# A change to a kernel

A Trainium2 kernel in Tile. Each change is traced through the code before it is run; then its result is given, and at the end why.

## The inputs

From the reference program:

~~~python
D_MODEL = 1024
BATCH = 1
SEQ = 2048
DEPTH = 2
N_MIXERS = 2
RMS_EPS = 1e-6
LN_EPS = 1e-5
CHUNK = 128
A_WIDTH = 2 * D_MODEL
A_GROUPS = 8
A_GROUP_DIM = A_WIDTH // A_GROUPS
B_WIDTH = 3 * D_MODEL // 2
B_HEADS = 12
B_HEAD_DIM = B_WIDTH // B_HEADS
CONV_WIDTH = 4
RG_C = 8.0
N_A_LAYERS = (DEPTH + 1) // 2
N_B_LAYERS = DEPTH // 2
kernel_name = "hybrid_sgu_rglru_trunk"
_drawn_inputs = setup_inputs
def setup_inputs(seed: int = 0) -> dict:
    key = jax.random.key(seed)
    ks = jax.random.split(key, 20)
    f32 = jnp.float32
    x = jax.random.normal(ks[0], (BATCH, SEQ, D_MODEL), f32)
    norm_w = 1.0 + 0.05 * jax.random.normal(ks[1], (DEPTH, D_MODEL), f32)
    a_w_in = jax.random.normal(ks[2], (N_A_LAYERS, D_MODEL, 3 * A_WIDTH), f32) * D_MODEL ** -0.5
    a_ln_w = 1.0 + 0.05 * jax.random.normal(ks[3], (N_A_LAYERS, A_WIDTH), f32)
    a_ln_b = 0.02 * jax.random.normal(ks[4], (N_A_LAYERS, A_WIDTH), f32)
    a_w_s = jax.random.normal(ks[5], (N_A_LAYERS, A_GROUPS, CHUNK, CHUNK), f32) * CHUNK ** -0.5
    a_b_s = 1.0 + 0.05 * jax.random.normal(ks[6], (N_A_LAYERS, A_GROUPS, CHUNK), f32)
    a_w_out = jax.random.normal(ks[7], (N_A_LAYERS, A_WIDTH, D_MODEL), f32) * A_WIDTH ** -0.5
    b_w_in = jax.random.normal(ks[8], (N_B_LAYERS, D_MODEL, 2 * B_WIDTH), f32) * D_MODEL ** -0.5
    b_conv_w = jax.random.normal(ks[9], (N_B_LAYERS, CONV_WIDTH, B_WIDTH), f32) * CONV_WIDTH ** -0.5
    b_conv_b = 0.02 * jax.random.normal(ks[10], (N_B_LAYERS, B_WIDTH), f32)
    b_gate_a_w = jax.random.normal(ks[11], (N_B_LAYERS, B_HEADS, B_HEAD_DIM, B_HEAD_DIM), f32) * B_HEAD_DIM ** -0.5
    b_gate_a_b = 0.02 * jax.random.normal(ks[12], (N_B_LAYERS, B_WIDTH), f32)
    b_gate_x_w = jax.random.normal(ks[13], (N_B_LAYERS, B_HEADS, B_HEAD_DIM, B_HEAD_DIM), f32) * B_HEAD_DIM ** -0.5
    b_gate_x_b = 0.02 * jax.random.normal(ks[14], (N_B_LAYERS, B_WIDTH), f32)
    a_c = jax.random.uniform(ks[15], (N_B_LAYERS, B_WIDTH), f32, minval=0.9, maxval=0.999)
    a0 = a_c ** (1.0 / RG_C)
    b_lambda = jnp.log(a0) - jnp.log1p(-a0)
    b_w_out = jax.random.normal(ks[16], (N_B_LAYERS, B_WIDTH, D_MODEL), f32) * B_WIDTH ** -0.5
    norm_f_w = 1.0 + 0.05 * jax.random.normal(ks[17], (D_MODEL,), f32)
    return {
        "x": x, "norm_w": norm_w,
        "a_w_in": a_w_in, "a_ln_w": a_ln_w, "a_ln_b": a_ln_b,
        "a_w_s": a_w_s, "a_b_s": a_b_s, "a_w_out": a_w_out,
        "b_w_in": b_w_in, "b_conv_w": b_conv_w, "b_conv_b": b_conv_b,
        "b_gate_a_w": b_gate_a_w, "b_gate_a_b": b_gate_a_b,
        "b_gate_x_w": b_gate_x_w, "b_gate_x_b": b_gate_x_b,
        "b_lambda": b_lambda, "b_w_out": b_w_out,
        "norm_f_w": norm_f_w,
    }
def setup_inputs(seed=0):
    import zlib
    import numpy as np
    out = dict(_drawn_inputs(seed))
    spreads = {}
    factors = {'a_ln_w': 4.599,
     'a_ln_b': 22.41,
     'a_b_s': 2.999,
     'b_gate_a_b': 55.233,
     'b_gate_x_b': 27.137}
    for name, (base, spread) in spreads.items():
        noise = np.random.default_rng([zlib.crc32(name.encode()), seed]).standard_normal(out[name].shape)
        drawn = base * np.exp(spread * noise) if base else spread * noise
        out[name] = __import__('jax').numpy.asarray(drawn.astype(out[name].dtype))
    for name, factor in factors.items():
        out[name] = (out[name] * factor).astype(out[name].dtype)
    return out
~~~

## The kernel

This version passes the check below. Parts that the changes do not touch are left out, as marked.

~~~python
from contextlib import ExitStack
import numpy as np
import concourse.bass as bass
import concourse.tile as tile
from concourse import mybir
from concourse._compat import with_exitstack
F32 = mybir.dt.float32
F32R = mybir.dt.float32r
AF = mybir.ActivationFunctionType
ALU = mybir.AluOpType
P = 128
D = 1024
S = 2048
AW = 2048
BW = 1536
NH = 12
T = 512
TB = 2 * T
NB = S // TB
RMS_EPS = 1e-6
LN_EPS = 1e-5
C_NA, C_NB, C_NF = 0, 8, 16
C_LNW, C_LNB = 24, 40
C_CW, C_CB = 56, 104
C_GA, C_GX, C_LAM = 116, 128, 140
# ... lines 26 to 37 stand in the diff
    wops = ctx.enter_context(tc.tile_pool(name="wops", bufs=8))
    raws = ctx.enter_context(tc.tile_pool(name="raws", bufs=4))
    smp = ctx.enter_context(tc.tile_pool(name="smp", bufs=2))
    work = ctx.enter_context(tc.tile_pool(name="work", bufs=12))
    pjp = ctx.enter_context(tc.tile_pool(name="pjp", bufs=3, space=bass.MemoryType.PSUM))
    pbp = ctx.enter_context(tc.tile_pool(name="pbp", bufs=2, space=bass.MemoryType.PSUM))
    def pj(name):
        return pjp.tile([P, 2, T], F32, tag="pj", name=name)
    def pb(name):
        return pbp.tile([P, T], F32, tag="pb", name=name)
    def wk(name):
        return work.tile([P, 1032], F32, tag="wk", name=name)[:, :TB].rearrange(
            "p (a t) -> p a t", a=2
        )
    def sm(name, tag="sm"):
        return smp.tile([P, T], F32, tag=tag, name=name)
    def split(dst, src):
        nc.scalar.copy(dst[:, 0], src)
        nc.vector.tensor_tensor(dst[:, 1], src, dst[:, 0].bitcast(F32), ALU.subtract)
    saved = {}
    made = []
    def wop(name):
        return wops.tile([P, 2, T], F32R, tag="wop", name=name)
    def prep_v(i, c):
        st = {}
        def load(k):
            def f():
                st[k] = raws.tile([P, 2, T], F32, tag="raw", name=f"rv{i}_{c}_{k}")
                nc.sync.dma_start(
                    st[k], WV[c * 8 + 2 * k : c * 8 + 2 * k + 2].rearrange("k p t -> p k t")
                )
            return f
        def make(kt):
            def f():
                t = wop(f"wv{i}_{c}_{kt}")
                split(t, st[kt // 2][:, kt % 2, :])
                return t
            return f
        return [((i, "v", c, kt), make(kt), load(kt // 2) if kt % 2 == 0 else None)
                for kt in range(8)]
# ... lines 78 to 84 stand in the diff
                nc.sync.dma_start(st[h], WI[m, h])
        def make(p):
            def f():
                lf, rt = st[0], st[1]
                if p == 1:
# ... lines 90 to 109 stand in the diff
                    saved[m, p] = tc.dram_tile([P, 2, T], F32, name=f"keep{m}_{p}")
                    nc.sync.dma_start(saved[m, p], t.bitcast(F32))
# ... lines 112 to 125 stand in the diff
            st[0] = raws.tile([P, 2, T], F32, tag="raw", name=f"rg{i}_{b}")
            nc.sync.dma_start(st[0][:, 0], WG[b])
        def make():
            t = wop(f"wg{i}_{b}")
            split(t, st[0][:, 0])
            return t
        return [((i, "g", b), make, load)]
    def woven(items, more={}):
        out, prev = [], None
        for k, it in enumerate([*items, None]):
            o = {key[2]: (key, f, load) for key, f, load in it} if it else {}
            for p in (1, -4, 5, -3, 6, 2, 7):
                if p > 0 and it:
                    out.append(o[p])
                if p < 0 and prev:
                    out.append(prev[-p])
                out += more.get((k, p), [])
            prev = o
# ... lines 144 to 150 stand in the diff
        for c in range(4):
            units = prep_v(i, c)
            if i == 0 and c > 0:
                more = ahead.pop(0) + ahead.pop(0)
                for kt in range(8):
                    stream.append(units[kt])
                    stream += more[2 * kt : 2 * kt + 2]
            else:
# ... lines 159 to 179 stand in the diff
    at = {}
    for k, (key, _, _) in enumerate(stream):
        if key is not None:
            at[key] = len(at)
    loads, makes = [0, 0], [0, 0]
    def advance(c, n, f):
        while c[0] < len(stream) and c[1] <= n:
            key, make, load = stream[c[0]]
            f(key, make, load)
            c[0] += 1
            c[1] += key is not None
    def take(key):
        def load(key, make, load):
            if load is not None:
                load()
        def make(key, make, load):
            t = make()
            if key is not None:
                ready[key] = t
        advance(loads, at[key] + FAR, load)
        advance(makes, at[key] + LOOK, make)
        return ready.pop(key)
    def mm3(out, sh, sl, mh, ml, first, last):
        for n, (s, m) in enumerate(((sh, mh), (sh, ml), (sl, mh))):
            nc.tensor.matmul(
                out, lhsT=s, rhs=m, start=first and n == 0, stop=last and n == 2,
                skip_group_check=True,
            )
    pp = const.tile([P, N_PAR], F32, name="pp")
    nc.sync.dma_start(pp, par)
    def col(c):
        return pp[:, c : c + 1]
    ones = const.tile([P, P], F32, name="ones")
    eps = const.tile([P, 2], F32, name="eps")
    halo = const.tile([P, NH, 3], F32, name="halo")
    state = const.tile([P, NH], F32, name="state")
    c8 = const.tile([P, NH], F32, name="c8")
    c8n = const.tile([P, NH], F32, name="c8n")
    nc.gpsimd.memset(ones, 1.0)
    warm = pb("warm")
    for _ in range(10):
# ... lines 221 to 224 left out
    nc.gpsimd.memset(state, 0.0)
    sgu = {}
    def setup_sgu():
        wc = wk("wcT0")
        wcv = wc.rearrange("p a t -> p (a t)").rearrange("p (g t) -> p g t", t=P)
        nc.sync.dma_start(wcv, wsT)
# ... lines 231 to 234 left out
        bsb = wk("bsb")
        nc.sync.dma_start(bsb.rearrange("p a t -> p (a t)"), bs.broadcast_to([P, 1024]))
        bsv = bsb.rearrange("p a (g t) -> p (a g) t", t=P)
        rs = pj("rs")
        for h in range(2):
            nc.tensor.matmul(
                rs[:, h, :], lhsT=ones, rhs=wcv[:, 4 * h : 4 * h + 4, :], start=True, stop=True
            )
        rsv = rs.rearrange("p a (g t) -> p (a g) t", t=P)
        b2 = [wk(f"bias2_{h}") for h in range(2)]
        for j in range(16):
            nc.vector.scalar_tensor_tensor(
                b2[j // 8].rearrange("p a (g t) -> p (a g) t", t=P)[:, j % 8, :],
                rsv[:, j // 2, :], col(C_LNB + j), bsv[:, j // 2, :], ALU.mult, ALU.add,
            )
        sgu[0] = (wc, *b2)
        sgu["d"] = [tc.dram_tile([P, 2, T], F32, name=f"sgud{k}") for k in range(3)]
        for d, t in zip(sgu["d"], sgu[0]):
            nc.sync.dma_start(d, t)
    def load_sgu(i):
        ts = [wk(f"sgu{i}_{k}") for k in range(3)]
        for d, t in zip(sgu["d"], ts):
            nc.sync.dma_start(t, d)
        sgu[i] = tuple(ts)
    def setup_lru():
        lam = pp[:, C_LAM : C_LAM + NH]
        tmp = sm("lr")
        e, z, z2, acc = (tmp[:, 16 * k : 16 * k + NH] for k in range(4))
        nc.scalar.activation(e, lam, AF.Abs)
        nc.scalar.activation(e, e, AF.Exp, scale=-1.0)
# ... lines 265 to 278 left out
        nc.scalar.activation(m, x, AF.Identity, bias=eps[:, e : e + 1], scale=scale)
# ... lines 280 to 284 left out
    class Norm:
        def __init__(self, name):
            self.name, self.acc, self.n = name, None, 0
        def add(self, t, eng=nc.vector):
            for kk in range(2):
                if self.acc is None:
                    self.acc = sm(f"sa_{self.name}", "acc")
                    nc.scalar.activation(self.acc, t[:, kk, :], AF.Square)
                else:
                    q = sm(f"sq_{self.name}_{self.n}")
                    nc.scalar.activation(q, t[:, kk, :], AF.Square)
                    eng.tensor_tensor(self.acc, self.acc, q, ALU.add)
                self.n += 1
        def finish(self, r):
            st = pb(f"st_{self.name}")
            nc.tensor.matmul(st, lhsT=ones, rhs=self.acc, start=True, stop=True)
            rsqrt(r, st, sm(f"nm_{self.name}"), self.acc, 1.0 / D, 0)
# ... lines 302 to 305 left out
    QUADS = [(a, th, g) for g in range(2) for th in range(2) for a in range(2)]
# ... lines 307 to 314 left out
    def top(name):
        return tops.tile([P, 2, 2, T], F32R, tag="top", name=name)
    def top_of(name, src):
        t = top(name)
        split(t, src)
        return t
    class Sums:
        def __init__(self, name, q, have=None):
            self.name, self.q, self.o = name, q, dict(have or {})
        def make(self, *ps):
# ... lines 325 to 340 left out
    class Pair:
        def __init__(self, i, m, tp, outs, c21, finish):
            self.i, self.m, self.tp, self.outs = i, m, tp, outs
            self.c21, self.finish = c21, finish
            self.id = f"{i}_{m}"
        def mm(self, p, out, first):
            w = take((self.i, self.m, p))
            for n in range(4):
                ws = slice(n * P, (n + 1) * P)
                t = self.tp[n // 2][p]
                mm3(
                    out, w[:, 0, ws], w[:, 1, ws], t[:, 0, n % 2, :], t[:, 1, n % 2, :],
                    first and n == 0, n == 3,
                )
# ... lines 355 to 379 left out
    def run_pairs(pairs, hooks):
# ... lines 381 to 398 left out
    def out_round(i, m0, tp, x, after=None, orders=(MADE, MADE)):
        for g in range(2):
            acc = {}
            def mm(p, out, first):
                w = take((i, m0 + g, p))
                for n in range(2):
                    for kk in range(2):
                        ws = slice((2 * n + kk) * P, (2 * n + kk + 1) * P)
                        mm3(
                            out[:, n], w[:, 0, ws], w[:, 1, ws], tp[p][:, 0, kk, :],
                            tp[p][:, 1, kk, :], first and kk == 0, kk == 1,
                        )
# ... lines 411 to 421 left out
    def load_y(i, name, yd):
        q = []
        for a in range(2):
            t = tops.tile([P, 2, 2, T], F32, tag="top", name=f"{name}_{a}")
            nc.sync.dma_start(t, yd[a].rearrange("h p k t -> p h k t"))
            q.append(t)
        return Sums(name, {(a, th): q[a][:, th] for a in range(2) for th in range(2)}).make(*USED)
    def y_tile(name):
        return tc.dram_tile([2, 2, P, 2, T], F32, name=name)
    def spill_y(yd, j, a, t):
        nc.sync.dma_start(yd[a].rearrange("h p k t -> p h k t")[:, :, j % 2, :], t)
    def a_values(i, bt, step):
        vd = [tc.dram_tile([8, P, T], F32, name=f"vd{i}_{c}") for c in range(4)]
        stats = const.tile([P, 8, 4, 6], F32, tag="bn", name=f"bn{i}")
        def mm(c, kt, w, tt, out):
            n, a = kt // 2, kt % 2
            b = bt[a, tt // 4][n // 2]
            ts = slice((tt % 4) * P, (tt % 4 + 1) * P)
            mm3(
                out, b[:, 0, n % 2, ts], b[:, 1, n % 2, ts], w[:, 0], w[:, 1], kt == 0, kt == 7
            )
# ... lines 443 to 453 left out
        for th in range(2):
# ... lines 455 to 461 left out
        for c in range(1, 4):
            acc = [pj(f"pv{i}_{c}_{k}") for k in range(3)]
            last = [pb(f"pv{i}_{c}_{k}") for k in range(3, 5)]
            for kt in range(8):
                wt = take((i, "v", c, kt))
                for tt in range(8):
                    out = acc[tt // 2][:, tt % 2] if tt < 6 else last[tt - 6]
                    mm(c, kt, wt, tt, out)
# ... lines 470 to 472 left out
            evict(c, 6, last)
# ... lines 474 to 476 left out
        rs = const.tile([P, 3, 8], F32, tag="rstd", name=f"rstd{i}")
        rsqrt(rs[:, 0], mv[:, :, 1], rs[:, 1], rs[:, 2], 1.0, 1)
        return vd, mv, rs[:, 0]
    def a_gates(i, tp, values):
        vd, mv, rstd = values
        wc, *b2 = sgu[i]
        wcv = wc.rearrange("p a t -> p (a t)").rearrange("p (g t) -> p g t", t=P)
        yd = [y_tile(f"ya{i}_{r}") for r in range(4)]
        u, v, s = {}, {}, {}
        def load_v(j):
            v[j] = []
            for th in range(2):
                t = wk(f"vl{i}_{j}_{th}")
# ... lines 490 to 494 left out
                for n in range(4):
                    tt = 4 * th + n
                    nc.vector.tensor_scalar(
                        tv[:, n], tv[:, n], mv[:, tt, 0:1], rstd[:, tt : tt + 1],
                        ALU.subtract, ALU.mult,
                    )
                v[j].append(tv)
        def spatial(j, cc):
            t = wk(f"sp{i}_{j}_{cc}")
            bias = b2[j // 4].rearrange("p a (g t) -> p (a g) t", t=P)
            k = (2 * j + cc) % 8
            for th in range(2):
                pS = pb(f"ps{i}_{j}_{cc}{th}")
# ... lines 508 to 512 left out
                nc.vector.scalar_tensor_tensor(
                    t[:, th].rearrange("p (n t) -> p n t", t=P),
                    pS.rearrange("p (n t) -> p n t", t=P), col(C_LNW + 2 * j + cc),
                    bias[:, k : k + 1, :].broadcast_to([P, 4, P]), ALU.mult, ALU.add,
                )
            nc.vector.tensor_tensor(u[j][cc], u[j][cc], t, ALU.mult)
        def outs(name):
            return lambda: (wk(f"{name}a"), wk(f"{name}b"))
        def act(f):
            return lambda dst, src: nc.scalar.activation(dst, src, f)
        def end_u(j):
            def f(oa, ob):
                nc.scalar.activation(oa, oa, AF.Gelu_apprx_tanh)
                nc.scalar.activation(ob[:, 1], ob[:, 1], AF.Gelu_apprx_tanh)
                u[j] = (oa, ob)
            return f
        def end_g(j):
            def f(oa, ob):
                nc.scalar.activation(ob[:, 1], ob[:, 1], AF.Silu)
                nc.scalar.activation(oa, oa, AF.Silu)
                for cc, t in ((1, ob), (0, oa)):
                    nc.vector.tensor_tensor(u[j][cc], u[j][cc], t, ALU.mult)
                    spill_y(yd[j // 2], j, cc, u[j][cc])
            return f
        pairs, hooks = [], {}
        load_v(0)
        for j in range(8):
            pairs.append(Pair(
                i, I_UG + 2 * j, tp, outs(f"u{i}_{j}"), act(AF.Gelu_apprx_tanh), end_u(j)
            ))
            pairs.append(Pair(
                i, I_UG + 2 * j + 1, tp, outs(f"g{i}_{j}"), act(AF.Silu), end_g(j)
            ))
            k = 2 * j + 1
            hooks[k, 4] = [lambda j=j: spatial(j, 0)]
            hooks[k, 6] = [lambda j=j: spatial(j, 1)]
            if j < 7:
                hooks[k, 6].append(lambda j=j: load_v(j + 1))
# ... lines 551 to 564 stand in the diff
            for k in range(3):
                nc.vector.scalar_tensor_tensor(
                    xf, xb[:, k : k + TB], col(C_CW + 4 * n + k), xf, ALU.mult, ALU.add
                )
            self.ch = work.tile([P, 2, T], F32R, tag="wk", name=f"xch{self.id}")
# ... lines 570 to 670 stand in the diff
                t = x[a, th, g]
                for kk in range(2):
                    c = C_NF + 4 * g + 2 * kk + a
                    nc.vector.scalar_tensor_tensor(
                        t[:, kk], t[:, kk], col(c), rb, ALU.mult, ALU.mult
                    )
                nc.sync.dma_start(ov[g, a][:, :, span(i, th)], t)
    class Half:
        def __init__(self, i, th):
            self.i, self.th, self.x = i, th, {}
        def load(self, in_tops=False):
            i, th = self.i, self.th
            if not in_tops:
                self.x = load_x(i, th, "xa")
                return
            for g in range(2):
                t = tops.tile([P, 2, 2, T], F32, tag="top", name=f"xt{i}_{g}")
                for a in range(2):
                    nc.sync.dma_start(t[:, a], xv[g, a][:, :, span(i, th)])
                    self.x[a, th, g] = t[:, a]
        def norm(self, eng=nc.vector):
            i, th = self.i, self.th
            nm = Norm(f"a{i}_{th}")
            for g in range(2):
                for a in range(2):
                    nm.add(self.x[a, th, g], eng)
            self.r = sm(f"ra{i}_{th}", "rb")
            nm.finish(self.r)
        def scale(self):
            for g in range(2):
                for a in range(2):
                    t = self.x[a, self.th, g]
                    for kk in range(2):
                        c = C_NA + 4 * g + 2 * kk + a
                        nc.vector.scalar_tensor_tensor(
                            t[:, kk], t[:, kk], col(c), self.r, ALU.mult, ALU.mult
                        )
        def split(self, bt):
            for g in range(2):
                for a in range(2):
                    bt.setdefault((a, self.th), []).append(
                        top_of(f"b{self.i}_{a}{self.th}{g}", self.x[a, self.th, g])
                    )
    first = Half(0, 0)
    first.load()
    first.norm()
    first.scale()
    bt = {}
    first.split(bt)
    second = Half(0, 1)
    pending = []
    for i in range(NB):
        tpa = {}
        def step(c, kt):
            if c > 0:
                return
            if kt == 0:
                if i == 0:
                    second.load(True)
                    second.norm()
                    second.scale()
                second.split(bt)
            if kt in (1, 3) and pending:
                pending.pop(0)()
            if kt in (8, 12):
                g = (kt - 8) // 4
                have = {1: bt[0, 0][g], 2: bt[1, 0][g], 3: bt[1, 1][g]}
                hx = first.x | second.x
                q = {(a, th): hx[a, th, g] for a in range(2) for th in range(2)}
                tpa[g] = Sums(f"ha{i}_{g}", q, have)
                tpa[g].make(*((5, 6, 7, 4) if g == 0 else (5,)))
            if kt == 14:
                if i == 0:
                    setup_sgu()
                    setup_lru()
                else:
                    load_sgu(i)
        values = a_values(i, bt, step)
        tpa[1].make(6, 7, 4)
        yd = a_gates(i, [tpa[0].o, tpa[1].o], values)
        x = {}
        tp = load_y(i, f"ya{i}_0", yd[0])
        for th in range(2):
# ... lines 754 to 814 stand in the diff
                r = sm(f"rf{i}_{th}", "rb")
# ... lines 816 to 849 stand in the diff
    def outs(w):
        r = w.shape[0] // 512
        v = w.reshape(r, 2, 2, P, 2, 2, 2, P)
# ... lines 853 to 865 stand in the diff
    import concourse.bacc as bacc
    from concourse.bass_utils import run_bass_kernel_spmd
    def cols(a):
        return np.asarray(a).reshape(-1, P).T
    conv = np.asarray(b_conv_w)[0].reshape(4, NH, P).transpose(2, 1, 0).reshape(P, 4 * NH)
    par = np.concatenate(
        [
            cols(norm_w[0]), cols(norm_w[1]), cols(norm_f_w), cols(a_ln_w[0]), cols(a_ln_b[0]),
            conv, cols(b_conv_b[0]), cols(b_gate_a_b[0]), cols(b_gate_x_b[0]), cols(b_lambda[0]),
# ... lines 875 to 887 stand in the diff
        "in_bs": np.asarray(a_b_s)[0].reshape(1, 1024),
    }
    arrays = {k: np.ascontiguousarray(a) for k, a in arrays.items()}
    nc = bacc.Bacc("TRN2", target_bir_lowering=False, num_devices=1, dynamic_dma_scratch_size=1024)
    args = [
        nc.dram_tensor(k, a.shape, mybir.dt.from_np(a.dtype), kind="ExternalInput").ap()
        for k, a in arrays.items()
    ]
    args.append(nc.dram_tensor("outT", (D, S), F32, kind="ExternalOutput").ap())
    with tile.TileContext(nc) as tc:
        trunk(tc, *args)
    r = run_bass_kernel_spmd(nc, [arrays], core_ids=[0])
    return np.ascontiguousarray(r.results[0]["outT"].T)[None]
~~~

## The check

Each version is built for the chip and then run in the instruction-level simulator with its race detector on. The run must end, and the outputs must be finite and agree with the reference within bounds. A version can fail by a data race, a semaphore race, a deadlock, NaN or inf, wrong values, a read of memory that it has not written, or a refusal by the build. The simulator fills memory that was never written with NaN and refuses most reads of bytes that still belong to an earlier tile. Tile gives a tile its slot at its first write; tiles of one tag take their slots in the order in which the code first writes them, while other ready work may be reordered; a deadlock over slots is found when the kernel is built.

## Change 1, to the kernel above

~~~diff
--- before.py
+++ after.py
@@ -26,12 +26,11 @@
 N_PAR = 152
 MADE = (1, 5, 6, 2, 7, 3, 4)
 USED = (1, 5, 6, 2, 7, 4, 3)
-I_UG, I_AO, I_BI, I_BO = 0, 16, 24, 36
-N_ITEMS = 42
-EARLY = range(I_BI, I_BI + 4)
-ENDS = (1, 6, 2, 7, 4, 5, 3)
+I_UG, I_AO = 0, 16
+N_ITEMS = 24
+AG = ((0, 0), (1, 0), (0, 1), (1, 1))
 @with_exitstack
-def trunk(ctx: ExitStack, tc: tile.TileContext, xT, WI, WV, WG, par, wsT, bs, outT):
+def trunk(ctx: ExitStack, tc: tile.TileContext, xT, WI, WV, WB, WO, WG, par, wsT, bs, outT):
     nc = tc.nc
     const = ctx.enter_context(tc.tile_pool(name="const", bufs=1))
     tops = ctx.enter_context(tc.tile_pool(name="tops", bufs=14))
@@ -78,7 +77,6 @@
     def prep_item(i, m, keep=False, use=True):
         st = {}
         tag = f"{i}_{m}" if use else f"c{m}"
-        eng = nc.vector if use else nc.gpsimd
         def load():
             for h in range(2):
                 st[h] = raws.tile([P, 2, T], F32, tag="raw", name=f"raw{tag}_{h}")
@@ -90,20 +88,20 @@
                     src = lf[:, 0]
                 elif p == 5:
                     src = st["s"] = sm(f"s{tag}")
-                    eng.tensor_tensor(src, rt[:, 0], rt[:, 1], ALU.add)
+                    nc.vector.tensor_tensor(src, rt[:, 0], rt[:, 1], ALU.add)
                 elif p == 6:
                     src = st["s"]
-                    eng.tensor_tensor(src, src, lf[:, 0], ALU.subtract)
+                    nc.vector.tensor_tensor(src, src, lf[:, 0], ALU.subtract)
                 elif p == 2:
                     src = lf[:, 1]
                 elif p == 7:
                     src = rt[:, 0]
-                    eng.tensor_tensor(src, lf[:, 0], src, ALU.subtract)
+                    nc.vector.tensor_tensor(src, lf[:, 0], src, ALU.subtract)
                 elif p == 4:
                     src = rt[:, 1]
                 else:
                     src = lf[:, 1]
-                    eng.tensor_tensor(src, src, st["s"], ALU.subtract)
+                    nc.vector.tensor_tensor(src, src, st["s"], ALU.subtract)
                 t = wop(f"w{tag}_{p}")
                 split(t, src)
                 if keep:
@@ -112,14 +110,26 @@
                 return t
             return f
         return [((i, m, p), make(p), load if p == 1 else None) for p in MADE]
-    def load_item(i, m, order=MADE):
+    def load_item(i, m):
         def make(p):
             def f():
                 t = wop(f"w{i}_{m}_{p}")
                 nc.sync.dma_start(t.bitcast(F32), saved[m, p])
                 return t
             return f
-        return [((i, m, p), make(p), None) for p in order]
+        return [((i, m, p), make(p), None) for p in MADE]
+    def prep_two(keys, name, src):
+        st = {}
+        def load():
+            st[0] = raws.tile([P, 2, T], F32, tag="raw", name=f"r{name}")
+            nc.sync.dma_start(st[0], src)
+        def make(k):
+            def f():
+                t = wop(f"w{name}_{k}")
+                split(t, st[0][:, k])
+                return t
+            return f
+        return [(key, make(k), load if k == 0 else None) for k, key in enumerate(keys)]
     def prep_g(i, b):
         st = {}
         def load():
@@ -144,7 +154,7 @@
         return out
     ahead = [
         [(None, f, load) for _, f, load in prep_item(0, m, keep=True, use=False)]
-        for m in [*range(I_AO, I_BI), *range(I_BO, N_ITEMS), *EARLY]
+        for m in range(I_AO, N_ITEMS)
     ]
     stream = []
     for i in range(NB):
@@ -159,21 +169,33 @@
                 stream += units
         more = {}
         if i == 0:
-            for k in (0, 2, 4, 5, 6, 7, 8, 9, 10, 12, 13, 14):
+            for k in (0, 4):
                 n = ahead.pop(0)
                 more |= {(k, 6): n[:3], (k, 2): n[3:6], (k, 7): n[6:]}
         stream += woven([prep_item(i, m) for m in range(I_UG, I_AO)], more)
-        for m in range(I_AO, I_BI):
+        for m in range(I_AO, N_ITEMS):
             stream += load_item(i, m)
-        stream += woven(
-            [
-                prep_item(i, m, keep=True) if i == 0 and m not in EARLY else load_item(i, m)
-                for m in range(I_BI, I_BO)
-            ],
-            {(2 * b + 1, 2): prep_g(i, b) for b in range(6)},
-        )
-        for m in range(I_BO, N_ITEMS):
-            stream += load_item(i, m, ENDS if (i, m) == (NB - 1, N_ITEMS - 1) else MADE)
+        for n in range(NH):
+            tile_x, tile_g = (
+                prep_two([(i, "b", n, z, u) for u in range(2)], f"b{i}_{n}{z}", WB[n, z])
+                for z in range(2)
+            )
+            if n == 0:
+                stream += [tile_x[0], tile_g[0], tile_x[1], tile_g[1]]
+                continue
+            stream += tile_x
+            if n % 2 == 1:
+                stream += prep_g(i, n // 2)
+            stream += tile_g
+        for a, g in AG:
+            for r in range(2):
+                stream += prep_two(
+                    [(i, "o", r, a, g, kk) for kk in range(2)], f"o{i}_{r}{a}{g}", WO[r, g, a]
+                )
+        for a, g in AG:
+            stream += prep_two(
+                [(i, "o", 2, a, g, kk) for kk in range(2)], f"o{i}_2{a}{g}", WO[2, g, a]
+            )
     assert not ahead
     LOOK, FAR = 4, 8
     ready = {}
@@ -551,14 +573,21 @@
         run_pairs(pairs, hooks)
         return yd
     class Head:
-        def __init__(self, i, n):
+        def __init__(self, i, n, gw, yd):
             self.i, self.n, self.id = i, n, f"{i}_{n}"
-        def conv(self, xb):
+            self.gw, self.yd = gw, yd
+        def flat(self, t):
+            return t.rearrange("p a t -> p (a t)")
+        def conv(self, px, rb):
             n = self.n
+            xb = work.tile([P, 1032], F32, tag="wk", name=f"xb{self.id}")
+            nc.vector.tensor_tensor(
+                xb[:, 3 : 3 + TB].rearrange("p (a t) -> p a t", a=2), px, rb, ALU.mult
+            )
             nc.gpsimd.tensor_copy(xb[:, 0:3], halo[:, n, :])
             nc.gpsimd.tensor_copy(halo[:, n, :], xb[:, TB : TB + 3])
             xc = self.xc = wk(f"xc{self.id}")
-            xf = xc.rearrange("p a t -> p (a t)")
+            xf = self.flat(xc)
             nc.scalar.activation(
                 xf, xb[:, 3 : 3 + TB], AF.Identity, bias=col(C_CB + n), scale=col(C_CW + 4 * n + 3)
             )
@@ -570,101 +599,119 @@
             self.cl = work.tile([P, 2, T], F32R, tag="wk", name=f"xcl{self.id}")
             nc.scalar.copy(self.ch, xc)
             nc.vector.tensor_tensor(self.cl, xc, self.ch.bitcast(F32), ALU.subtract)
-        def gates(self, th, w):
+        def silu(self, pg, rb):
+            self.sg = wk(f"sg{self.id}")
+            nc.vector.tensor_tensor(self.sg, pg, rb, ALU.mult)
+            nc.scalar.activation(self.sg, self.sg, AF.Silu)
+        def gates(self):
             n = self.n
-            if th == 0:
-                self.r = wk(f"r{self.id}")
-                self.gi = wk(f"gi{self.id}")
-            for g, dst, c in ((0, self.r, C_GA), (1, self.gi, C_GX)):
-                ps = pb(f"pg{self.id}_{g}{th}")
+            if n % 2 == 0:
+                self.gw[0] = take((self.i, "g", n // 2))
+            w = self.gw[0]
+            ps = [pj(f"pr{self.id}"), [pb(f"pi{self.id}{th}") for th in range(2)]]
+            for g in range(2):
                 o = (2 * (n % 2) + g) * P
-                mm3(
-                    ps, w[:, 0, o : o + P], w[:, 1, o : o + P], self.ch[:, th], self.cl[:, th],
-                    True, True,
-                )
-                nc.scalar.activation(dst[:, th], ps, AF.Sigmoid, bias=col(c + n))
-        def rest(self, sg, yd):
-            n = self.n
-            r, gi = self.r, self.gi
-            nc.vector.tensor_tensor(gi, gi, self.xc, ALU.mult)
-            a, q = wk(f"a{self.id}"), wk(f"q{self.id}")
-            nc.scalar.activation(a, r, AF.Exp, scale=c8[:, n : n + 1])
+                for th in range(2):
+                    mm3(
+                        ps[g][:, th] if g == 0 else ps[g][th], w[:, 0, o : o + P],
+                        w[:, 1, o : o + P], self.ch[:, th], self.cl[:, th], True, True,
+                    )
+            self.r, self.gi = wk(f"r{self.id}"), wk(f"gi{self.id}")
+            nc.scalar.activation(self.r, ps[0], AF.Sigmoid, bias=col(C_GA + n))
+            for th in range(2):
+                nc.scalar.activation(self.gi[:, th], ps[1][th], AF.Sigmoid, bias=col(C_GX + n))
+        def decay(self):
+            n, r, q = self.n, self.r, self.xc
+            nc.vector.tensor_tensor(self.gi, self.gi, self.xc, ALU.mult)
+            self.a = wk(f"a{self.id}")
+            nc.scalar.activation(self.a, r, AF.Exp, scale=c8[:, n : n + 1])
             nc.scalar.activation(r, r, AF.Tanh, scale=c8n[:, n : n + 1])
-            nc.scalar.activation(q, a, AF.Square)
+            nc.scalar.activation(q, self.a, AF.Square)
             nc.vector.scalar_tensor_tensor(r, q, 1.0, r, ALU.add, ALU.mult)
+        def scan(self):
+            n, gi = self.n, self.gi
+            r, a, q, g = (self.flat(t) for t in (self.r, self.a, self.xc, gi))
             nc.scalar.activation(r, r, AF.Sqrt)
-            nc.vector.tensor_tensor(gi, gi, r, ALU.mult)
-            qf, af, gf = (t.rearrange("p a t -> p (a t)") for t in (q, a, gi))
-            nc.vector.tensor_tensor_scan(
-                qf, af, gf, state[:, n : n + 1], ALU.mult, ALU.add
-            )
-            nc.gpsimd.tensor_copy(state[:, n : n + 1], qf[:, TB - 1 : TB])
-            nc.vector.tensor_tensor(sg, q, sg, ALU.mult)
-            spill_y(yd, n // 2, n % 2, sg)
-    def b_branch(i, tp, rb, tail, norm, finish):
+            nc.vector.tensor_tensor(g, g, r, ALU.mult)
+            nc.vector.tensor_tensor_scan(q, a, g, state[:, n : n + 1], ALU.mult, ALU.add)
+            nc.gpsimd.tensor_copy(state[:, n : n + 1], q[:, TB - 1 : TB])
+            nc.vector.tensor_tensor(self.sg, self.xc, self.sg, ALU.mult)
+            spill_y(self.yd[n // 4], n // 2, n % 2, self.sg)
+    def b_branch(i, hb, rb, hooks):
         yd = [y_tile(f"yb{i}_{r}") for r in range(3)]
-        xb, sg = {}, {}
-        heads = [Head(i, n) for n in range(NH)]
         gw = {}
-        def outs_x(b):
-            def f():
-                full = [
-                    work.tile([P, 1032], F32, tag="wk", name=f"xb{i}_{b}{h}") for h in range(2)
-                ]
-                xb[b] = full
-                return tuple(
-                    t[:, 3 : 3 + TB].rearrange("p (a t) -> p a t", a=2) for t in full
-                )
-            return f
-        def outs_g(b):
-            return lambda: (wk(f"sga{i}_{b}"), wk(f"sgb{i}_{b}"))
-        def c21(dst, src):
-            nc.vector.tensor_tensor(dst, src, rb[:, 0], ALU.mult)
-        def end_x(b):
-            def f(oa, ob):
-                nc.vector.tensor_tensor(oa, oa, rb, ALU.mult)
-                heads[2 * b].conv(xb[b][0])
-                nc.vector.tensor_tensor(ob[:, 1], ob[:, 1], rb[:, 1], ALU.mult)
-            return f
-        def end_g(b):
-            def f(oa, ob):
-                nc.vector.tensor_tensor(oa, oa, rb, ALU.mult)
-                nc.vector.tensor_tensor(ob[:, 1], ob[:, 1], rb[:, 1], ALU.mult)
-                nc.scalar.activation(oa, oa, AF.Silu)
-                nc.scalar.activation(ob, ob, AF.Silu)
-                sg[b] = (oa, ob)
-            return f
-        def gate(n, th):
-            def f():
-                if n % 2 == 0 and th == 0:
-                    gw[n // 2] = take((i, "g", n // 2))
-                heads[n].gates(th, gw[n // 2])
-            return f
-        def rest(n):
-            return lambda: heads[n].rest(sg[n // 2][n % 2], yd[n // 4])
-        pairs, hooks = [], {}
-        for b in range(6):
-            pairs.append(Pair(i, I_BI + 2 * b, tp, outs_x(b), c21, end_x(b)))
-            pairs.append(Pair(i, I_BI + 2 * b + 1, tp, outs_g(b), c21, end_g(b)))
-            a = 2 * b
-            last = b == 5
-            second = lambda a=a: heads[a + 1].conv(xb[a // 2][1])
-            if not last:
-                k = 2 * b + 2
-                for n, fs in (
-                    ((k - 1, 5), [second]), ((k, 3), [gate(a, 0)]), ((k, 4), [gate(a, 1), rest(a)]),
-                    ((k + 1, 0), [gate(a + 1, 0)]), ((k + 1, 1), [gate(a + 1, 1), rest(a + 1)]),
-                ):
-                    hooks.setdefault(n, []).extend(fs)
+        heads = [Head(i, n, gw, yd) for n in range(NH)]
+        def proj(out, n, z, us=(0, 1)):
+            for u in us:
+                w = take((i, "b", n, z, u))
+                for a, th in ((0, 0), (1, 1), (0, 1), (1, 0)):
+                    t = hb[a, th, u]
+                    for kk in range(2):
+                        o = (2 * kk + a) * P
+                        mm3(
+                            out[:, th], w[:, 0, o : o + P], w[:, 1, o : o + P], t[:, 0, kk],
+                            t[:, 1, kk], u == 0 and a == th and kk == 0,
+                            u == 1 and a != th and kk == 1,
+                        )
+        def after(n, k):
+            for f in hooks.get((n, k), ()):
+                f()
+        for n in range(NH):
+            px = pj(f"px{i}_{n}")
+            if n == 0:
+                pg = pj(f"pg{i}_{n}")
+                for u in range(2):
+                    proj(px, n, 0, (u,))
+                    proj(pg, n, 1, (u,))
+                after(0, 0)
             else:
-                tail.extend((
-                    [gate(a, 0)], [gate(a, 1)], [rest(a), second], [gate(a + 1, 0)],
-                    [gate(a + 1, 1), rest(a + 1)],
-                ))
-        hooks.setdefault((0, 2), []).append(norm)
-        hooks.setdefault((0, 4), []).append(finish)
-        run_pairs(pairs, hooks)
-        return yd
+                proj(px, n, 0)
+                heads[n - 1].gates()
+            heads[n].conv(px, rb)
+            if n > 0:
+                heads[n - 1].decay()
+                pg = pj(f"pg{i}_{n}")
+                proj(pg, n, 1)
+            heads[n].silu(pg, rb)
+            if n > 0:
+                heads[n - 1].scan()
+            after(n, 1)
+        return yd, heads[-1]
+    def load_yb(i, r, yd):
+        out = {}
+        for a in range(2):
+            t = tops.tile([P, 2, 2, T], F32, tag="top", name=f"yr{i}_{r}{a}")
+            nc.sync.dma_start(t, yd[r][a].rearrange("h p k t -> p h k t"))
+            for th in range(2):
+                out[a, th] = top_of(f"yb{i}_{r}{a}{th}", t[:, th])
+        return out
+    def b_out(i, rs, y, x, hooks, halves=False):
+        w = {}
+        def mm(r, a, g, th, out):
+            for kk in range(2):
+                if (r, a, g, kk) not in w:
+                    w[r, a, g, kk] = take((i, "o", r, a, g, kk))
+                t = w[r, a, g, kk]
+                for j in range(4):
+                    yt = y[r][j % 2, th]
+                    o = j * P
+                    mm3(
+                        out[:, kk], t[:, 0, o : o + P], t[:, 1, o : o + P], yt[:, 0, j // 2],
+                        yt[:, 1, j // 2], r == rs[0] and j == 0, r == rs[-1] and j == 3,
+                    )
+        groups = [[(a, g, th)] for th in range(2) for a, g in AG] if halves else [
+            [(a, g, th) for th in range(2)] for a, g in AG
+        ]
+        for k, group in enumerate(groups):
+            out = {q: pj(f"po{i}_{rs[0]}{k}{q[2]}") for q in group}
+            for r in rs:
+                for q in group:
+                    mm(r, *q, out[q])
+            for a, g, th in group:
+                t = x[a, th, g]
+                nc.vector.tensor_tensor(t, t, out[a, g, th], ALU.add)
+            for f in hooks.get(k, ()):
+                f()
     def store(i, th, x, rb):
         for g in range(2):
             for a in range(2):
@@ -754,61 +801,50 @@
             x.update(load_x(i, th, "x"))
         xd = {k: tc.dram_tile([P, 2, T], F32, name=f"xd{i}_{k[0]}{k[1]}{k[2]}") for k in QUADS}
         nm = [Norm(f"b{i}_{th}") for th in range(2)]
-        q = {0: {}, 1: {}}
-        sb = {g: Sums(f"hb{i}_{g}", q[g]) for g in range(2)}
-        def ready_b(g, a, th):
+        hb = {}
+        def ready_b(g, a, th, i=i, x=x, xd=xd, nm=nm, hb=hb):
             def f():
                 t = x[a, th, g]
                 nc.sync.dma_start(xd[a, th, g], t)
-                q[g][a, th] = wk(f"hq{i}_{a}{th}{g}")
+                o = hb[a, th, g] = top(f"hb{i}_{a}{th}{g}")
                 for kk in range(2):
-                    c = C_NB + 4 * g + 2 * kk + a
-                    nc.scalar.activation(q[g][a, th][:, kk], t[:, kk], AF.Copy, scale=col(c))
-            return f
-        def make_b(g, *ps):
-            return lambda: sb[g].make(*ps)
-        def norm_b(g, eng):
-            def f():
-                for th in range(2):
-                    for a in range(2):
-                        nm[th].add(x[a, th, g], eng)
+                    w = col(C_NB + 4 * g + 2 * kk + a)
+                    nc.scalar.activation(o[:, 0, kk], t[:, kk], AF.Copy, scale=w)
+                    nc.vector.scalar_tensor_tensor(
+                        o[:, 1, kk], t[:, kk], w, o[:, 0, kk].bitcast(F32), ALU.mult, ALU.subtract
+                    )
+                nm[th].add(t)
             return f
         after = {
-            (0, 4): [ready_b(0, a, th) for a, th in ((0, 0), (0, 1), (1, 1), (1, 0))],
-            (1, 1): [make_b(0, 1)],
-            (1, 5): [make_b(0, 5), norm_b(0, nc.gpsimd)],
-            (1, 6): [make_b(0, 6)],
-            (1, 2): [make_b(0, 2), ready_b(1, 0, 0)],
-            (1, 7): [make_b(0, 7), ready_b(1, 1, 1), make_b(1, 1)],
-            (1, 3): [make_b(0, 4), make_b(0, 3), ready_b(1, 0, 1), make_b(1, 5)],
-            (1, 4): [ready_b(1, 1, 0), make_b(1, 6, 2, 7, 4, 3)],
+            (g, p): [ready_b(g, a, th)]
+            for g in range(2)
+            for p, a, th in ((2, 0, 0), (7, 1, 1), (3, 0, 1), (4, 1, 0))
         }
         for r in range(4):
             out_round(i, I_AO + 2 * r, tp, x, after if r == 3 else None)
             if r < 3:
                 tp = load_y(i, f"ya{i}_{r + 1}", yd[r + 1])
-        rb = wk(f"rbb{i}")
+        rb = tops.tile([P, 2, 2, T], F32, tag="top", name=f"rbb{i}")[:, 0]
         def finish_b():
             for th in range(2):
                 nm[th].finish(rb[:, th])
-        tail = []
-        yd = b_branch(i, [sb[0].o, sb[1].o], rb, tail, norm_b(1, nc.vector), finish_b)
+        y = {}
+        def get_y(r, i=i, y=y):
+            def f():
+                y[r] = load_yb(i, r, yd)
+            return f
+        yd, tail = b_branch(i, hb, rb, {(0, 0): [finish_b]})
+        y[0] = load_yb(i, 0, yd)
         x = {}
-        tp = load_y(i, f"yb{i}_0", yd[0])
-        for f in tail[0] + tail[1]:
-            f()
-        def reload(g):
-            for k in QUADS:
-                if k[2] == g:
+        last = i == NB - 1
+        nf = [Norm(f"f{i}_{th}") for th in range(2)]
+        def reload(*keys, i=i, x=x, xd=xd):
+            def f():
+                for k in keys:
                     x[k] = wk(f"xr{i}_{k[0]}{k[1]}{k[2]}")
                     nc.sync.dma_start(x[k], xd[k])
-        reload(0)
-        for f in tail[2] + tail[3] + tail[4]:
-            f()
-        reload(1)
-        nf = [Norm(f"f{i}_{th}") for th in range(2)]
-        last = i == NB - 1
-        def add_f(g, a, th):
+            return f
+        def add_f(a, g, th, nf=nf, x=x):
             return lambda: nf[th].add(x[a, th, g])
         def end_f(th, i=i, x=x, nf=nf):
             def f():
@@ -816,34 +852,35 @@
                 nf[th].finish(r)
                 store(i, th, x, r)
             return f
-        QS = ((0, 0), (1, 0), (0, 1), (1, 1))
-        for r in range(3):
-            after = {}
-            if r == 2:
-                after[0, 4] = [add_f(0, *k) for k in QS]
-                if last:
-                    after[1, 2] = [add_f(1, 0, 0)]
-                    after[1, 4] = [add_f(1, 1, 0)]
-                    after[1, 5] = [end_f(0), add_f(1, 1, 1)]
-                    after[1, 3] = [add_f(1, 0, 1), end_f(1)]
-                else:
-                    after[1, 4] = [add_f(1, *k) for k in QS]
-                    first, second, bt = Half(i + 1, 0), Half(i + 1, 1), {}
-                    first.load()
-                    second.load(True)
-                    first.norm(nc.gpsimd)
-                    second.norm(nc.gpsimd)
-                    first.scale()
-                    first.split(bt)
-                    second.scale()
-            out_round(i, I_BO + 2 * r, tp, x, after, (MADE, ENDS if last and r == 2 else MADE))
-            if r < 2:
-                tp = load_y(i, f"yb{i}_{r + 1}", yd[r + 1])
+        def end_tail(tail=tail):
+            tail.gates()
+            tail.decay()
+            tail.scan()
+        y[1] = load_yb(i, 1, yd)
+        xk = [(a, th, g) for a, g in AG for th in range(2)]
+        reload(*xk[:2])()
+        hooks = {0: [end_tail, reload(*xk[2:])], 1: [get_y(2)]}
+        if not last:
+            first, second, bt = Half(i + 1, 0), Half(i + 1, 1), {}
+            hooks[2] = [first.load, lambda: second.load(True)]
+            hooks[3] = [lambda: first.norm()]
+        b_out(i, (0, 1), y, x, hooks)
+        if last:
+            hooks = {k + 4 * th: [add_f(a, g, th)] for th in range(2) for k, (a, g) in enumerate(AG)}
+            hooks[4].append(end_f(0))
+            hooks[7].append(end_f(1))
+        else:
+            hooks = {k: [add_f(a, g, th) for th in range(2)] for k, (a, g) in enumerate(AG)}
+            for k, f in (
+                (0, first.scale), (0, lambda: first.split(bt)), (1, lambda: second.norm()),
+                (2, second.scale),
+            ):
+                hooks[k].append(f)
+        b_out(i, (2,), y, x, hooks, last)
         if not last:
             pending = [end_f(0), end_f(1)]
 def pack(a_w_in, a_w_out, b_w_in, b_gate_a_w, b_gate_x_w, b_w_out):
     win, wout = a_w_in[0], a_w_out[0]
-    bin_, bout = b_w_in[0], b_w_out[0]
     def quarters(w):
         m = w.shape[1] // 256
         return w.reshape(4, 2, P, m, 2, P).transpose(3, 4, 2, 1, 0, 5).reshape(m, 2, P, 2, 512)
@@ -853,13 +890,17 @@
         return v.transpose(0, 4, 6, 3, 2, 5, 1, 7).reshape(2 * r, 2, P, 2, 512)
     u, g = quarters(win[:, :AW]), quarters(win[:, 2 * AW :])
     ug = np.stack([u, g], 1).reshape(16, 2, P, 2, 512)
-    bx, bg = quarters(bin_[:, :BW]), quarters(bin_[:, BW:])
-    bi = np.stack([bx, bg], 1).reshape(12, 2, P, 2, 512)
-    items = np.concatenate([ug, outs(wout), bi, outs(bout)], 0)
+    items = np.concatenate([ug, outs(wout)], 0)
+    wb = b_w_in[0].reshape(2, 4, P, 2, NH, P).transpose(4, 3, 2, 0, 1, 5)
+    wo = b_w_out[0].reshape(3, 4, P, 2, 2, 2, P).transpose(0, 3, 5, 2, 4, 1, 6)
+    wb, wo = (np.ascontiguousarray(w) for w in (wb, wo))
     wv = win[:, AW : 2 * AW].reshape(8, P, 4, 512).transpose(2, 0, 1, 3).reshape(32, P, 512)
     gates = np.stack([b_gate_a_w[0], b_gate_x_w[0]], 1)
     gates = gates.reshape(6, 2, 2, P, P).transpose(0, 3, 1, 2, 4)
-    return items, wv, np.ascontiguousarray(gates).reshape(6, P, 512)
+    return (
+        items, wv, wb.reshape(NH, 2, P, 2, 512), wo.reshape(3, 2, 2, P, 2, 512),
+        np.ascontiguousarray(gates).reshape(6, P, 512),
+    )
 def kernel(x, norm_w, a_w_in, a_ln_w, a_ln_b, a_w_s, a_b_s, a_w_out,
            b_w_in, b_conv_w, b_conv_b, b_gate_a_w, b_gate_a_b,
            b_gate_x_w, b_gate_x_b, b_lambda, b_w_out, norm_f_w):
@@ -875,13 +916,15 @@
         ],
         1,
     )
-    items, values, gates = pack(
+    items, values, wb, wo, gates = pack(
         *(np.asarray(a) for a in (a_w_in, a_w_out, b_w_in, b_gate_a_w, b_gate_x_w, b_w_out))
     )
     arrays = {
         "in_xT": np.asarray(x)[0].T,
         "in_w": items,
         "in_v": values,
+        "in_wb": wb,
+        "in_wo": wo,
         "in_g": gates,
         "in_par": par,
         "in_wsT": np.asarray(a_w_s)[0].transpose(2, 0, 1),
~~~

### Trace

1. The diff, hunk by hunk.
- Constants: item list shrinks to 24; `AG` added; `trunk` gains `WB`, `WO`.
- `prep_item`: `eng` becomes `nc.vector`. `load_item` loses `order`; `prep_two` added (tags "raw", "wop").
- Stream: the `ahead`, `more`, per-head "b" and "o" sections are rewritten.
- `Head`, `b_branch`, `load_yb`, `b_out`: Strassen-like pairs give way to plain products; PSUM tags "pj" and "pb"; SBUF tags "wk" and "top".
- Main loop: `hb` tops, `rb` in a top, hooks for the tail, norms of the next `Half` moved into hooks of `b_out`; tags "acc", "sm", "rb".
- `pack` and `kernel`: two new arrays.

2. `ahead` count. `range(I_AO, N_ITEMS)` is 16..23, 8 items. In `i == 0`, each `c` in 1, 2, 3 pops two (6), and `k in (0, 4)` pops two more. 8 in all, so `assert not ahead` holds. `saved[m, p]` exists for items 16..23, which `load_item` reads.

3. Does the order of `take` match the stream for the heads? n=0: stream is x0, g0, x1, g1; the loop `for u in range(2)` calls `proj(px, n, 0, (u,))`, then `proj(pg, n, 1, (u,))`: same. n=1: `proj(px)` takes x0, x1; `heads[0].gates()` takes `(i,"g",0)`; then g0, g1. The stream puts `prep_g(i, 0)` between. n=2: `heads[1].gates()` takes nothing, since 1 is odd. n=11: `heads[10].gates()` takes 5, as `prep_g(i, 11 // 2)` provides. The tail head 11 reuses `gw[0]`. It closes.

4. Weight layout. `wb` from D = (u, q, p), N = (z, head, col), transposed to (head, z, p, u, q, col); a slice `WB[n, z]` is [P, 2, 512], and `o = (2 * kk + a) * P` picks q = 2kk + a, the numbering also in `C_NB + 4 * g + 2 * kk + a`. For `wo`: rows (r, j, p), columns (g, kk, a, col), transposed to (r, g, a, p, kk, j, col); `WO[r, g, a]` is [P, 2, 512]. Head 4r + j stands at `spill_y(yd[n // 4], n // 2, n % 2, ...)`, so slot (a = j % 2, k = (n // 2) % 2 = j // 2), which is how `yt = y[r][j % 2, th]` and `yt[:, 0, j // 2]` read it. Right.

5. PSUM flags in `proj`. Order (0,0), (1,1), (0,1), (1,0). Bank th=0 meets a=0 first with start at u=0, kk=0, and ends with a=1, u=1, kk=1. Bank th=1 meets a=1 first, a=0 last. Each th is 512 fp32, its own 2 KiB bank, so one start clears only its own accumulation (the Trainium skill, PSUM page: `first_mm` clears the bank of its output). In `b_out`, `out[:, kk]` likewise owns a bank, with start at `r == rs[0] and j == 0`. Fine.

6. Slots of "wk" (12) in the head loop. At `decay` for n-1: xc, sg, r, gi, a of n-1 are five; xc, ch, cl, xb of n are four, and sg of n comes next: ten at most. In `b_out` for i=0: 8 `x` tiles after the tail is done, then `first.load` adds 4, making 12. It fits exactly.

7. Slots of "top" (14). Before the heads: hb 8, rb 1, and the remaining `tp`. With seven sums in `tp` (parts of `Sums` are left out), four hb after g=0 give 11; g=1 frees sums as it goes. In `b_out`: y0 and y1 are 8, y2 4, its raw pair 2, making 14; the raw pair is freed by the splits before `second.load(True)` needs 2. No block is shown here.

8. "wop" (8). In the halves pass for the last block, `w` keeps 4 groups x 2 = 8 tiles over both th, and nothing follows in the stream. Exactly 8.

9. Tag "acc" of `smp`, `bufs=2`. `Norm.add` makes `self.acc = sm(f"sa_{self.name}", "acc")` at its first add, and the last accessor is `finish`, whose `rsqrt(..., self.acc, ...)` uses it too. Walk i = 0 (NB = 2, so `last` is False):
- nm[0], nm[1]: allocated in `ready_b`, finished by `finish_b` in hook (0, 0). Both slots free.
- First `b_out`, k=3: `first.norm()` takes one slot, and finishes inside `norm`. Free again.
- Second `b_out`, hooks[0]: `add_f(a, g, 0)`, `add_f(a, g, 1)`. nf[0].acc and nf[1].acc are written. Both slots taken.
- hooks[1]: two more adds, then `second.norm()`. This needs a third "acc" tile.
- Neither nf is finished: `pending = [end_f(0), end_f(1)]` is set after `b_out`, and popped only in the next block's `step` at `kt in (1, 3)`.

10. Can that third accumulator simply wait while later work goes ahead and frees nf[0]? The finish of nf[0] needs all its adds, including those of hooks[2] and hooks[3]. Each such add writes `q = sm(f"sq_...")` of tag "sm", also two slots. `second.norm` is written earlier, with 7 squares of the same tag. First writes within a tag follow code order, so those 7 must be placed before the q tiles of hooks[2]. The squares do not read acc, but each is released by `eng.tensor_tensor(self.acc, self.acc, q, ALU.add)`, which needs second's acc. Two squares fill the tag and the third waits.

11. So the cycle is: second.acc waits for the release of nf[0].acc; that waits for nf[0]'s later adds and `finish`; those adds wait for "sm" slots behind second's squares; those squares wait for second.acc. A second closure exists over "pb": `st_a1_1` of `second.norm` comes before `st_f0_0` in code order, and its matmul reads second.acc.

12. Did the earlier text avoid it? There `first.norm(nc.gpsimd)` and `second.norm(nc.gpsimd)` ran while hooks were being built, before `out_round` ran any `add_f`; the two accumulators were finished before nf took the slots. The change moves `second.norm` between the nf adds, so the count of live accumulators goes from two to three.

13. Could `second.norm` in i=0's `step` be meant instead? That one, guarded by `if i == 0`, is for the first block's `second`. The name was rebound to `Half(i + 1, 1)`, and the lambda in hooks[1] looks it up at call time, so the object is the new one with its own acc. Nothing shortens the chain.

14. Other places. For the last block: nf[0] and nf[1] take the two accumulators, no `Half` exists, and each is finished at hooks[4] and hooks[7]. hooks[4] runs `add_f` for th=1 before `end_f(0)`, leaving two live. `rb[:, th]` as output of `finish` is SBUF fp32, and the products `px`, `rb` have one PSUM input only, which VectorE allows. No operand fault seen.

15. Weighing. No race or wrong layout was found; the accumulator cycle holds on every schedule that keeps first writes of a tag in order, and it is met when the build allocates slots, before any simulation. The forecast is a deadlock found by the build, in the i=0 final products at `second.norm()`.

Verdict before the run: it deadlocks (chance of passing: 4 in 100).

### Result

The version deadlocked.

~~~text
DeadlockException: Deadlock detected!
Tile sa_a1_1_7926 (needed by I-7927, InstActivation from kernel.py::314) is waiting for a slot of tag 'acc' of pool 'smp' (bufs=2); all of that tag's slots are held by sa_f0_0_7824, sa_f0_1_7829.
Tile sq_a1_1_3_7934 (needed by I-7935, InstActivation from kernel.py::317) is waiting for a slot of tag 'sm' of pool 'smp' (bufs=2); all of that tag's slots are held by sq_a1_1_1_7928, sq_a1_1_2_7931.
Tile wv1_1_0_8134 (needed by I-8135, InstTensorCopy from kernel.py::54) is waiting for a slot of tag 'wop' of pool 'wops' (bufs=8); all of that tag's slots are held by wv1_0_0_7963, wv1_0_1_7978, wv1_0_2_8043, wv1_0_3_8058, wv1_0_4_8118, wv1_0_5_8121, wv1_0_6_8126, wv1_0_7_8129.
Tile rv1_2_0_8451 (needed by I-8452, InstDMACopy from kernel.py::65) is waiting for a slot of tag 'raw' of pool 'raws' (bufs=4); all of that tag's slots are held by rv1_1_0_8116, rv1_1_1_8124, rv1_1_2_8132, rv1_1_3_8140.
Tile v1_0_0_8302 (needed by I-8303, InstActivation from kernel.py::468) is waiting for a slot of tag 'wk' of pool 'work' (bufs=12); all of that tag's slots are held by xa1_000_7601, xa1_001_7605, xa1_100_7603, xa1_101_7607, xr0_000_7189, xr0_001_7345, xr0_010_7191, xr0_011_7347, xr0_100_7341, xr0_101_7349, xr0_110_7343, xr0_111_7351.
If the tiles on a line above must be live at the same time, raise bufs= for their tag or give some of them another tag.
  line 940, in kernel: with tile.TileContext(nc) as tc:
~~~

## Trying a fix

Steps 9 to 11 already found it: sa_a1_1_7926 is `second.norm()`'s accumulator, and sa_f0_0_7824 and sa_f0_1_7829 are the unfinished nf pair. sq_a1_1_1_7928 and sq_a1_1_2_7931 fill tag 'sm'. The norm has to finish before nf's first add.

~~~diff
--- before.py
+++ after.py
@@ -864,5 +864,5 @@
             first, second, bt = Half(i + 1, 0), Half(i + 1, 1), {}
             hooks[2] = [first.load, lambda: second.load(True)]
-            hooks[3] = [lambda: first.norm()]
+            hooks[3] = [lambda: first.norm(), lambda: second.norm()]
         b_out(i, (0, 1), y, x, hooks)
         if last:
@@ -873,5 +873,5 @@
             hooks = {k: [add_f(a, g, th) for th in range(2)] for k, (a, g) in enumerate(AG)}
             for k, f in (
-                (0, first.scale), (0, lambda: first.split(bt)), (1, lambda: second.norm()),
+                (0, first.scale), (0, lambda: first.split(bt)),
                 (2, second.scale),
             ):
~~~

Both Half accumulators now finish in `hooks[3]` of the first `b_out`, before nf takes its two, and no slot is added. `second.load(True)` still precedes the norm. ra1_0 and ra1_1 fill the two "rb" slots until both scales, which come before rf0_0. The risk left is a second fault that the build stop hid: 12 "wk" and 14 "top" tiles fit exactly, and nothing has yet been simulated. Chance of passing: 82 in 100.

The patched version passed the check.

The run confirms that both Half norms fit ahead of the nf pair and that no second fault was hidden behind the build stop; the patched version was not run on a chip. The patch cures the fault by closing the Half accumulators in code order before the nf pair opens. The try's sentence that the norm has to finish before nf's first add is stricter than the rule: with two slots, it is enough that `second.norm()` stands before the first add of `nf[1]`, since one slot is then still open to it; no run tested that either. It gives up the placing of `second.norm()` among the final products. Ahead of the `add_f` entries in `hooks[0]` of the second `b_out` is another place, which no run tested.

## Why change 1 failed

The deciding rule is the check's: a tile takes its slot at its first write, in code order within a tag, and a slot frees only after the last use of its holder. With `bufs=2`, a third accumulator can therefore open only if one of the two open norms can finish without it.

The older kernel kept to this by calling both Half norms before the `out_round` that runs `add_f`.

On a chip. The build stops while the instructions are being ordered, so no program exists and nothing reaches a chip.

The trace in hindsight. Steps 9 and 10 decided it: step 9 counted three accumulators against two slots, and step 10 closed the cycle through "sm". The message bears out both.

Step 6's count of 12 is printed in the message as four `xa1` and eight `xr0` tiles. The "pb" closure of step 11 follows from code order, but the message does not list it. Step 7 rested on the left-out body of `Sums` for its seven sums. The patched version, with the same tops, ends the doubts about layout, flags and space as far as the check goes.

To carry over. When a change moves a reduction into hooks between the steps of other reductions, count the accumulators of its tag that are open at each hook against `bufs`, and see whether any open one can finish without a tile that must queue, in its own tag, behind a tile that needs the waiting accumulator for its first write or its release.
